# A change to a kernel

A Trainium2 kernel in Tile. Each change is traced through the code before it is run; then its result is given, and at the end why.

## The inputs

From the reference program:

~~~python
D_MODEL = 1024
BATCH = 1
SEQ = 1024
DEPTH = 2
DEC_BATCH = 8
DEC_SEQ = 1
PAST_LEN = 8192
PAGE_SIZE = 128
A_WIDTH = D_MODEL * 3 // 8
A_DK = 64
A_DV = 64
A_HEADS = A_WIDTH // A_DK
B_WIDTH = D_MODEL * 3 // 8
B_DV = 64
B_HEADS = B_WIDTH // B_DV
B_DK = B_DV // 2
B_QK = B_HEADS * B_DK
GLA_RANK = 16
GLA_TAU = 16.0
C_WIDTH = D_MODEL - A_WIDTH - B_WIDTH
C_GROUP = 16
C_GROUPS = C_WIDTH // C_GROUP
C_STATE = 64
MIX_WIDTH = A_WIDTH + B_WIDTH + C_WIDTH
CHUNK = 64
NORM_EPS = 1e-6
IN_SIZES = (A_WIDTH, A_WIDTH, A_WIDTH, A_WIDTH, B_QK, B_QK, B_WIDTH, B_WIDTH, GLA_RANK, C_WIDTH, C_WIDTH)
IN_TOTAL = sum(IN_SIZES)
kernel_name = 'hymba_style_hgrn2_gla_s5_step'
_first_inputs = setup_inputs
_narrow_inputs = setup_inputs
~~~

The reference program's inputs, by name, type and shape:

~~~text
x_prompt: float32 [1, 1024, 1024]
x_sample: float32 [8, 1, 1024]
state_hgrn: float32 [2, 8, 6, 64, 64]
state_gla: float32 [2, 8, 6, 32, 64]
state_s5_re: float32 [2, 8, 16, 64]
state_s5_im: float32 [2, 8, 16, 64]
norm_g: float32 [2, 1024]
w_in: float32 [2, 1024, 3216]
hg_lb_logits: float32 [2, 384]
hg_norm_g: float32 [2, 384]
gla_w2: float32 [2, 16, 192]
gla_b2: float32 [2, 192]
gla_norm_g: float32 [2, 384]
s5_A_re: float32 [2, 16, 64]
s5_A_im: float32 [2, 16, 64]
s5_B_re: float32 [2, 16, 64, 16]
s5_B_im: float32 [2, 16, 64, 16]
s5_C_re: float32 [2, 16, 16, 64]
s5_C_im: float32 [2, 16, 16, 64]
s5_D: float32 [2, 256]
s5_log_dt: float32 [2, 16]
s5_w_glu: float32 [2, 256, 256]
s5_b_glu: float32 [2, 256]
w_out: float32 [2, 1024, 1024]
final_norm_g: float32 [1024]
~~~

## The kernel

This version passes the check below. Parts that the changes do not touch are left out, as marked.

~~~python
import math
from contextlib import ExitStack, contextmanager
import concourse.bass as bass
import concourse.tile as tile
from concourse import mybir
from concourse._compat import with_exitstack
F32 = mybir.dt.float32
F32R = mybir.dt.float32r
I8 = mybir.dt.int8
AF = mybir.ActivationFunctionType
ALU = mybir.AluOpType
P = 128
NL = 2
T = 1024
ND = 8
NT = T + ND
KD = 8
BLK = [(0, 384), (384, 384), (768, 264)]
EPS = 1e-6
LASTU = 2
RANGE = 42.0
FLOOR = -44.0
PI = 3.14159265358979
MAGIC = 12582912.0
C1, C2, C3 = 6.28125, 0.0019350051879882812, 3.019915981956753e-07
V_NG, V_HG, V_GG, V_B2, V_BG, V_LR, V_LI, V_DT, V_FG, V_LB, V_N = 0, 8, 11, 14, 16, 18, 26, 34, 42, 50, 56
NSLOT = 16
PU, PT, PV, PX, PY, PG = 1, 4, 0, 0, 1, 1
SCALE = [(range(8), ((0, 4), (4, 8))), ((0, 1, 2, 3, 4), ((5, 8), (0, 2), (2, 5))), ((0, 1), ((2, 5), (5, 8), (0, 2)))]
@with_exitstack
def tile_hybrid_step(ctx: ExitStack, tc: tile.TileContext, a: dict, nl=NL, limit=RANGE):
    nc = tc.nc
    V, S, G, TE, SY = nc.vector, nc.scalar, nc.gpsimd, nc.tensor, nc.sync
    cst = ctx.enter_context(tc.tile_pool(name="cst", bufs=1))
    lay = ctx.enter_context(tc.tile_pool(name="lay", bufs=1))
    big = ctx.enter_context(tc.tile_pool(name="big", bufs=1))
    slots = ctx.enter_context(tc.tile_pool(name="slots", bufs=1))
    wp = ctx.enter_context(tc.tile_pool(name="wp", bufs=1))
    tp = ctx.enter_context(tc.tile_pool(name="tp", bufs=1))
    ps = ctx.enter_context(tc.tile_pool(name="ps", bufs=1, space=bass.MemoryType.PSUM))
    dram = ctx.enter_context(tc.tile_pool(name="dram", bufs=1, space=bass.MemoryType.DRAM))
    free = [f"s{i}" for i in range(NSLOT)]
    LARGE = free[:6]
    owner = {}
    cnt = [0]
    def nm(s):
        cnt[0] += 1
        return f"{s}_{cnt[0]}"
    def alloc(name, shape, dt=F32):
        assert free, f"no slot for {name}: " + str(sorted(owner.values()))
        large = math.prod(shape[1:]) > NT
        t = next((t for t in free if (t in LARGE) == large or not wide[0]), None) or next(t for t in free if not large)
        free.remove(t)
        owner[t] = name
        x = slots.tile(shape, dt, tag=t, name=nm(name), padded_shape=None)
        tag_of[id(x)] = t
        keep.append(x)
        return x
    tag_of = {}
    keep = []
    wide = [False]
    def release(x):
        t = tag_of.pop(id(x))
        del owner[t]
        free.append(t)
    def psum(tag, shape=(P, 512), dt=F32):
        n = {"g": 2, "att": 1, "o": 2, "aux": 2}[tag]
        return ps.tile(list(shape), dt, tag=tag, bufs=n, name=nm("ps_" + tag))
    def tmp(tag, shape, dt=F32, bufs=1):
        return tp.tile(list(shape), dt, tag=tag, bufs=bufs, name=nm(tag))
    threads = []
    def tick():
        for th in list(threads):
            try:
                next(th)
            except StopIteration:
                threads.remove(th)
    def spawn(gen):
        threads.append(gen)
        return gen
    def need(n, large=0):
        while len(free) < n + large or sum(t in LARGE for t in free) < large:
            yield
    def room(n=1):
        for _ in range(4000):
            if len(free) >= n:
                return
            tick()
        raise AssertionError("slots: " + str(sorted(owner.values())))
    def pause(n):
        for _ in range(n):
            yield
    class Lock:
        def __init__(self):
            self.held = False
        def take(self):
            while self.held:
                yield
            self.held = True
        def give(self):
            self.held = False
    core_lock, dec_lock = Lock(), Lock()
    decodes = [0]
    def drain_decode(n):
        while decodes[0] < n:
            tick()
    def drain(th):
        while th in threads:
            tick()
    def act(out, in_, func, **kw):
        return S.activation(out=out, in_=in_, func=func, **kw)
    @contextmanager
    def foreign():
        with tc.manual_schedule(engines={mybir.EngineType.Activation}):
            yield
            S.preload_act_table_set("natural_log_exp_and_others")
    def mm(out, lhsT, rhs, start=True, stop=True):
        TE.matmul(out=out, lhsT=lhsT, rhs=rhs, start=start, stop=stop)
    ident = cst.tile([P, P], F32, name="ident")
    maskA = cst.tile([P, 64], I8, name="maskA")
    maskB = cst.tile([P, P], I8, name="maskB")
    maskD = cst.tile([P, P], I8, name="maskD")
    ones = cst.tile([P, P], F32, name="ones")
    V.memset(ones, 1.0)
    obd = cst.tile([P, P], F32R, name="obd")
# ... lines 126 to 129 left out
    zero = cst.tile([P, 1], F32, name="zero")
    V.memset(zero, 0.0)
    epsc = cst.tile([P, 1], F32, name="epsc")
    V.memset(epsc, EPS)
    atts = [cst.tile([P, 2, 2, P], F32, name=f"atts{i}") for i in range(2)]
    hh = big.tile([P, KD, NT], F32R, name="hh")
    def blocks(dt):
        return [big.tile([P, KD, n], dt, tag=f"lo{b}", name=nm("lo")) for b, (o, n) in enumerate(BLK)]
    lo = []
    x1d = dram.tile([P, KD, NT], F32, name="x1d")
    lv = {}
    def load_layer(l):
        vec = lay.tile([P, V_N], F32, tag="vec", bufs=2, name=nm("vec"))
        SY.dma_start(out=vec, in_=a["vec"][l])
        lv["vec"] = vec
    rn = big.tile([P, NT], F32, name="rn")
    def rstd(pr, b):
        o, n = BLK[b]
        r = rn[:, o:o + n]
        t = tmp("sl", [P, 512], F32R).bitcast(F32)[:, :n]
        act(out=r, in_=pr, func=AF.Ln, scale=1.0 / 1024.0, bias=epsc)
        act(out=r, in_=r, func=AF.Exp, scale=-0.5)
        V.tensor_tensor(out=t, in0=r, in1=r, op=ALU.mult)
        V.scalar_tensor_tensor(out=t, in0=pr, scalar=1024.0 * EPS, in1=t, op0=ALU.add, op1=ALU.mult)
        V.tensor_scalar(out=t, in0=t, scalar1=-0.5 / 1024.0, scalar2=1.5, op0=ALU.mult, op1=ALU.add)
        V.tensor_tensor(out=r, in0=r, in1=t, op=ALU.mult)
    def parts(x, k, b, vec):
        o, n = BLK[b]
        g = vec[:, V_NG + k:V_NG + k + 1]
        act(out=hh[:, k, o:o + n], in_=x, func=AF.Copy, scale=g)
        V.scalar_tensor_tensor(out=lo[b][:, k, :], in0=x, scalar=g, in1=hh[:, k, o:o + n].bitcast(F32),
                               op0=ALU.mult, op1=ALU.subtract)
    def first_parts(vec):
# ... lines 163 to 174 left out
        SY.dma_start(out=ident, in_=a["c_ident"])
        return xs
    def first_norm(xs, b):
        o, n = BLK[b]
# ... lines 179 to 190 left out
    class WStream:
        def __init__(self):
            self.q = []
            self.ready = {}
            self.loaded = 0
            self.split = 0
            self.raw = {}
        def push(self, src, dest=None):
            self.q.append((src, dest))
            return len(self.q) - 1
        def load(self, upto):
            while self.loaded <= min(upto, 2 * len(self.q) - 1):
                i, h = divmod(self.loaded, 2)
                r = wp.tile([P, 4, P], F32, tag="raw", bufs=2, name=nm("raw"))
                SY.dma_start(out=r, in_=self.q[i][0][:, 4 * h:4 * h + 4, :])
                self.raw[self.loaded] = r
                self.loaded += 1
        def do_split(self, upto, eng=None):
            while self.split <= min(upto, 4 * len(self.q) - 1):
# ... lines 210 to 214 left out
                if dest is None:
                    wh = wp.tile([P, 2, P], F32R, tag="wh", bufs=6, name=nm("wh"))
                    wl = wp.tile([P, 2, P], F32R, tag="wl", bufs=6, name=nm("wl"))
# ... lines 218 to 226 left out
        def get(self, i, k):
            self.do_split(4 * i + k // 2)
            wh, wl = self.ready[4 * i + k // 2]
            return wh[:, k % 2, :], wl[:, k % 2, :]
    W = WStream()
    def gemm_tile(i, blocks, rhs, evac, last=True, ks=range(KD), banks="ggg"):
        for b in blocks:
            o, n = BLK[b]
# ... lines 235 to 249 left out
    def hrhs(k, b):
        o, n = BLK[b]
        return hh[:, k, o:o + n], lo[b][:, k, :]
    flags = cst.tile([P, 32], F32, name="flags")
    V.memset(flags, 0.0)
    fin = cst.tile([P, 2], F32, name="fin")
    ok = cst.tile([1, 1], mybir.dt.int32, name="ok")
    fcol = [0]
    def flag_min(x2d, scale):
        c = fcol[0]
        fcol[0] += 1
        p0 = x2d.shape[0]
        V.tensor_reduce(out=flags[:p0, c:c + 1], in_=x2d, axis=mybir.AxisListType.X, op=ALU.min)
        if scale != 1.0:
            V.tensor_scalar(out=flags[:p0, c:c + 1], in0=flags[:p0, c:c + 1], scalar1=scale, scalar2=None, op0=ALU.mult)
    def softplus_neg(out, x, scale=1.0):
        act(out=out, in_=x, func=AF.Ln, scale=scale, bias=ones[:x.shape[0], 0:1])
    def sigmoid(out, z):
        act(out=out, in_=z, func=AF.Exp, scale=-1.0)
        softplus_neg(out, out)
        act(out=out, in_=out, func=AF.Exp, scale=-1.0)
    def cmul(e, dr, di, ar, ai, br, bi, t):
        e.tensor_tensor(out=dr, in0=ar, in1=br, op=ALU.mult)
        e.tensor_tensor(out=t, in0=ai, in1=bi, op=ALU.mult)
        e.tensor_tensor(out=dr, in0=dr, in1=t, op=ALU.subtract)
        e.tensor_tensor(out=di, in0=ar, in1=bi, op=ALU.mult)
        e.tensor_tensor(out=t, in0=ai, in1=br, op=ALU.mult)
        e.tensor_tensor(out=di, in0=di, in1=t, op=ALU.add)
    def series(i):
        return (-1.0) ** (i // 2) / math.factorial(i)
    def s5_prep(l, d):
        vec = lv["vec"]
        s5w = lay.tile([P, 4, 8, 16], F32, tag="s5w", name=nm("s5w"))
        SY.dma_start(out=s5w, in_=a["s5w"][l])
        sm = lay.tile([P, 16, 8], F32, tag="sm", name=nm("sm"))
        x0 = lay.tile([P, 2, 8, 8], F32, tag="x0", name=nm("x0"))
        SY.dma_start(out=x0, in_=a["x0"][l])
        pw = lay.tile([P, 2, 9, 8], F32, tag="pw", name=nm("pw"))
        pv = lay.tile([P, 2, 7, 8], F32, tag="pv", name=nm("pv"))
        bb = lay.tile([P, 2, 8, 16], F32, tag="bb", name=nm("bb"))
        cbd = lay.tile([P, 2, 4, 32], F32, tag="cbd", name=nm("cbd"))
        G.memset(cbd, 0.0)
        so = lay.tile([P, 2, 8, 8], F32, tag="so", name=nm("so"))
        lr, li, ldt = (vec[:, c:c + 8] for c in (V_LR, V_LI, V_DT))
        dt, ld, th, mag, m8, n, r, sn, cs, t1, t2, rd, cr, ci = (sm[:, i] for i in range(14))
        act(out=dt, in_=ldt, func=AF.Exp)
        V.tensor_tensor(out=ld, in0=lr, in1=dt, op=ALU.mult)
        V.tensor_tensor(out=th, in0=li, in1=dt, op=ALU.mult)
        act(out=mag, in_=ld, func=AF.Exp)
        act(out=m8, in_=ld, func=AF.Exp, scale=8.0)
        V.tensor_scalar(out=n, in0=th, scalar1=1.0 / (2 * PI), scalar2=MAGIC, op0=ALU.mult, op1=ALU.add)
        V.tensor_scalar(out=n, in0=n, scalar1=MAGIC, scalar2=None, op0=ALU.subtract)
        V.scalar_tensor_tensor(out=r, in0=n, scalar=-C1, in1=th, op0=ALU.mult, op1=ALU.add)
        V.scalar_tensor_tensor(out=r, in0=n, scalar=-C2, in1=r, op0=ALU.mult, op1=ALU.add)
        V.scalar_tensor_tensor(out=r, in0=n, scalar=-C3, in1=r, op0=ALU.mult, op1=ALU.add)
        V.tensor_scalar(out=r, in0=r, scalar1=3.1415925, scalar2=-3.1415925, op0=ALU.min, op1=ALU.max)
        yield
        V.tensor_scalar(out=r, in0=r, scalar1=0.25, scalar2=None, op0=ALU.mult)
        V.tensor_tensor(out=n, in0=r, in1=r, op=ALU.mult)
# ... lines 309 to 312 left out
        V.scalar_tensor_tensor(out=sn, in0=sn, scalar=1.0, in1=r, op0=ALU.add, op1=ALU.mult)
        V.tensor_scalar(out=cs, in0=cs, scalar1=1.0, scalar2=None, op0=ALU.add)
        for _ in range(2):
# ... lines 316 to 320 left out
        V.tensor_tensor(out=ar, in0=mag, in1=cs, op=ALU.mult)
        V.tensor_tensor(out=ai, in0=mag, in1=sn, op=ALU.mult)
        V.tensor_tensor(out=t1, in0=lr, in1=lr, op=ALU.mult)
        V.tensor_tensor(out=t2, in0=li, in1=li, op=ALU.mult)
        V.tensor_tensor(out=t1, in0=t1, in1=t2, op=ALU.add)
        V.reciprocal(out=rd, in_=t1)
        V.tensor_scalar(out=n, in0=ar, scalar1=-1.0, scalar2=None, op0=ALU.add)
        V.tensor_tensor(out=t1, in0=n, in1=lr, op=ALU.mult)
        V.tensor_tensor(out=t2, in0=ai, in1=li, op=ALU.mult)
        V.tensor_tensor(out=t1, in0=t1, in1=t2, op=ALU.add)
        V.tensor_tensor(out=cr, in0=t1, in1=rd, op=ALU.mult)
        V.tensor_tensor(out=t1, in0=ai, in1=lr, op=ALU.mult)
        V.tensor_tensor(out=t2, in0=n, in1=li, op=ALU.mult)
        V.tensor_tensor(out=t1, in0=t1, in1=t2, op=ALU.subtract)
        V.tensor_tensor(out=ci, in0=t1, in1=rd, op=ALU.mult)
# ... lines 336 to 348 left out
        def unit(ur, ui):
            V.tensor_tensor(out=t1, in0=ur, in1=ur, op=ALU.mult)
            V.tensor_tensor(out=t2, in0=ui, in1=ui, op=ALU.mult)
            V.tensor_tensor(out=t1, in0=t1, in1=t2, op=ALU.add)
            V.tensor_scalar(out=t1, in0=t1, scalar1=-0.5, scalar2=1.5, op0=ALU.mult, op1=ALU.add)
            V.tensor_tensor(out=ur, in0=ur, in1=t1, op=ALU.mult)
            V.tensor_tensor(out=ui, in0=ui, in1=t1, op=ALU.mult)
# ... lines 356 to 370 left out
    def s5_thread(l, dd, usd, udd, ud, st, s5w, x0, pw, pv, bb, cbd, so, m8):
        sp = lay.tile([P, 2, 8], F32, tag="sp", name=nm("sp"))
        sd = lay.tile([P, 2, 4, 8], F32, tag="sd", name=nm("sd"))
        t512 = tmp("t512", [P, 512])
        st["yk"] = []
        for hf in range(2):
# ... lines 377 to 380 left out
            U = alloc("s5U", [P, 8, 136])
# ... lines 382 to 387 left out
            E_ = alloc("s5E", [P, 2, 4, P])
# ... lines 389 to 399 left out
            PB = alloc("s5PB", [P, 2, 4, P])
# ... lines 401 to 467 left out
            W_ = alloc("s5W", [P, 2, 4, P])
# ... lines 469 to 498 left out
            O_ = alloc("s5O", [P, 2, 4, P])
# ... lines 500 to 528 left out
            ysd = dram.tile([8, 16, 8, P], F32, name=nm("ysd"))
            ydd = dram.tile([P, 8], F32, name=nm("ydd"))
# ... lines 531 to 547 left out
    def prep(l):
        s5["d"] = {}
        s5["th"] = spawn(s5_prep(l, s5["d"]))
    def layer(l, slow=False):
# ... lines 552 to 563 left out
        w2 = lay.tile([96, 192], F32R, tag="w2", name=nm("w2"))
        act(out=w2, in_=w2r, func=AF.Copy)
        V.tensor_tensor(out=w2[64:96], in0=w2r[64:96], in1=w2[64:96].bitcast(F32), op=ALU.subtract)
        dd = lay.tile([16, 16], F32, tag="dd", name=nm("dd"))
        SY.dma_start(out=dd, in_=a["dd"][l])
        UC0, VB0, QB0, KB0, QK1, VA0, F0, Q0, ZC0, ZB0, ZA0 = 0, 2, 5, 6, 7, 8, 11, 12, 20, 17, 22
        usd = dram.tile([2, P, 8, P], F32, name=nm("usd"))
        udd = dram.tile([2, P, 8], F32, name=nm("udd"))
        vdd = dram.tile([8, 768], F32, name=nm("vdd"))
# ... lines 573 to 580 left out
        V.tensor_copy(out=wr[:, :, :, 0:16], in_=w3)
        V.tensor_tensor(out=wr[:, :, :, 16:32], in0=w3, in1=wr[:, :, :, 0:16].bitcast(F32), op=ALU.subtract)
        ucp = [alloc("ucp", [P, 8, P]) for _ in range(2)]
        ud = tmp("ud", [P, 2, 8])
        def ev_uc(i):
            def ev(b, p):
                o, n = BLK[b]
                m = min(n, T - o)
                ks = lambda x: x.rearrange("p (k s) -> p k s", s=8)
                V.tensor_tensor(out=ucp[i].rearrange("p s k -> p k s")[:, o // 8:(o + m) // 8, :],
                                in0=ks(p[:, :m]), in1=ks(rn[:, o:o + m]), op=ALU.mult)
                if m < n:
                    V.tensor_tensor(out=ud[:, i], in0=p[:, m:n], in1=rn[:, T:NT], op=ALU.mult)
            return ev
# ... lines 595 to 613 left out
        def start(gen):
            spawn(gen)
            while slow and threads:
                tick()
            return gen
        def ev_copy(dst):
            def f(b, p):
                o, n = BLK[b]
                V.tensor_tensor(out=dst[:, o:o + n], in0=p, in1=rn[:, o:o + n], op=ALU.mult)
            return f
# ... lines 624 to 666 left out
        def chain(*gens):
            for g in gens:
                yield from g
# ... lines 670 to 704 left out
        def values(w0, part):
            vt = big.tile([P, 3 * NT], F32, tag=f"vx{part}", name=nm("v"))[:, :3072].rearrange("p (c f) -> p c f", f=384)
            for i in range(3):
                room(1)
                f = alloc("vf", [P, NT])
                gemm_tile(wt[w0 + i], [0, 1, 2], hrhs, ev_copy(f))
                spawn(turn(vt, f, part, i))
            return vt
        def turn(vt, f, part, i):
            for h in range(2):
                p = psum("aux")
                for c in range(4):
                    t0 = (4 * h + c) * P
                    TE.transpose(out=p[:, c * P:(c + 1) * P], in_=f[:, t0:t0 + P], identity=ident)
                act(out=vt[:, 4 * h:4 * h + 4, i * P:(i + 1) * P], in_=p.rearrange("p (c f) -> p c f", f=P),
                    func=AF.Copy)
                yield
            p = psum("aux")
            TE.transpose(out=p[:8, :P], in_=f[:, T:NT], identity=ident)
            vd = tmp("vd", [8, P])
            act(out=vd, in_=p[:8, :P], func=AF.Copy)
# ... lines 726 to 728 left out
        odec = lay.tile([P, 6, 8], F32, tag="odec", name=nm("odec"))
        def decay(g, x, pr, ch, sc, plus=None):
            nch = T // ch
            for c in range(nch):
                cs = slice(c * ch, (c + 1) * ch)
                V.tensor_tensor_scan(out=g[:, cs], data0=zero[:pr].to_broadcast([pr, ch]) if plus is None else plus[:, cs],
                                     data1=x[:, cs], initial=0.0, op0=ALU.add, op1=ALU.subtract)
            yield
# ... lines 737 to 742 left out
            flag_min(bm[:, :nch], sc)
            V.tensor_tensor(out=g3, in0=g3, in1=bm[:, :nch].unsqueeze(2).to_broadcast([pr, nch, ch]), op=ALU.subtract)
            V.tensor_scalar(out=g[:, :T], in0=g[:, :T], scalar1=-RANGE / sc, scalar2=RANGE / sc, op0=ALU.max, op1=ALU.min)
            yield
            act(out=ac[:, :nch], in_=ac[:, :nch], func=AF.Exp, scale=sc)
            return ac
        def factors(s, ac, n):
            x = s[:, :64 * n].rearrange("p (v c) -> p v c", c=n)
            G.tensor_copy(out=x, in_=ac[:, :n].unsqueeze(1).to_broadcast([s.shape[0], 64, n]))
            G.memset(x[:, :, 0:1], 0.0)
        def states(s, kv, n):
            V.tensor_tensor_scan(out=s[:, :64 * n], data0=s[:, :64 * n], data1=kv[:, :64 * n], initial=0.0,
                                 op0=ALU.mult, op1=ALU.add)
        def headnorm(po, half, dst):
            sq = tmp("sq", [P, 512])
            sh = tmp("sh", [P, 512], F32R)
            sl = tmp("sl", [P, 512], F32R)
            act(out=sq, in_=po, func=AF.Square)
            act(out=sh, in_=sq, func=AF.Copy)
            V.tensor_tensor(out=sl, in0=sq, in1=sh.bitcast(F32), op=ALU.subtract)
            yield
            pn = psum("aux")
            mm(pn, obd, sh, start=True, stop=False)
            mm(pn, obd, sl, start=False, stop=True)
            rs = tmp("sq", [P, 512])
            act(out=rs, in_=pn, func=AF.Ln, scale=1.0 / 64.0, bias=epsc)
            act(out=rs, in_=rs, func=AF.Exp, scale=-0.5)
            V.tensor_tensor(out=dst[:, 512 * half:512 * half + 512], in0=po, in1=rs, op=ALU.mult)
        def decode(pr, nh, kd, f8, k8, q8, head0, u0, sin, sout):
            yield from dec_lock.take()
            qbd = tmp("qbd", [P, 8, 32])[:pr]
            G.memset(qbd, 0.0)
            for h in range(nh):
                V.tensor_copy(out=qbd[h * kd:(h + 1) * kd, :, h], in_=q8[h * kd:(h + 1) * kd, :])
            sbs = []
            for b0 in (0, 4):
                sb = tmp("dS", [P, 4, 64], bufs=2)[:pr]
                vb = tmp("dV", [P, 4, 64])[:pr]
                SY.dma_start(out=sb, in_=sin[:, b0:b0 + 4, :])
                for h in range(nh):
                    SY.dma_start(out=vb[h * kd:(h + 1) * kd], in_=vdd[b0:b0 + 4, (head0 + h) * 64:(head0 + h) * 64 + 64]
                                 .unsqueeze(0).to_broadcast([kd, 4, 64]))
                yield
                G.tensor_tensor(out=sb, in0=sb, in1=f8[:, b0:b0 + 4].unsqueeze(2).to_broadcast([pr, 4, 64]), op=ALU.mult)
                G.tensor_tensor(out=vb, in0=vb, in1=k8[:, b0:b0 + 4].unsqueeze(2).to_broadcast([pr, 4, 64]), op=ALU.mult)
                G.tensor_tensor(out=sb, in0=sb, in1=vb, op=ALU.add)
                yield
                SY.dma_start(out=sout[:, b0:b0 + 4, :], in_=sb)
                sbs.append(sb)
            yield
            po = psum("aux")
            for i, sb in enumerate(sbs):
                for b in range(4):
                    mm(po[32 * b:32 * b + 32, 64 * i:64 * i + 64], qbd[:, 4 * i + b, :], sb[:, b, :])
            stg = tmp("dV", [P, 4, 64]).rearrange("p a b -> p (a b)")[:, :P]
            act(out=stg, in_=po[:, :P], func=AF.Copy)
            po = psum("aux")
            TE.transpose(out=po[:, :P], in_=stg, identity=ident)
            stg = tmp("dO", [P, 4, 4])[:, :nh]
            act(out=stg, in_=po[:, :P].rearrange("p (b h) -> p h b", h=32)[:, :nh], func=AF.Copy)
            for h in range(nh):
                u, hf = divmod(h, 2)
                for i in range(2):
                    SY.dma_start(out=odec[64 * hf:64 * hf + 64, u0 + u, 4 * i:4 * i + 4], in_=stg[64 * i:64 * i + 64, h, :])
            dec_lock.give()
            decodes[0] += 1
        def inputs_a(s1, s2, qs, x):
            with foreign():
                act(out=s2, in_=s1, func=AF.Sigmoid, scale=-1.0)
                act(out=s1, in_=s1, func=AF.Sigmoid)
                act(out=x, in_=qs, func=AF.Sigmoid)
            V.tensor_tensor(out=qs, in0=qs, in1=x, op=ALU.mult)
        def unit_a(j, s1, s2, qs):
# ... lines 816 to 829 left out
            q8 = tmp("q8", [P, 8], bufs=6)
            d = slice(T, NT)
            act(out=k8, in_=s1[:, d], func=AF.Exp, scale=-1.0)
            if l == 0:
# ... lines 834 to 854 left out
            yield
            kt, qt = s2, qs
            yield from core_lock.take()
            yield from need(1)
            ktm = alloc("ktm", [P, 8, P])
            for h in range(2):
                p = psum("aux")
                for i in range(4):
                    t0 = 512 * h + P * i
                    TE.transpose(out=p[:, i * P:(i + 1) * P], in_=kt[:, t0:t0 + P], identity=ident)
                act(out=ktm[:, 4 * h:4 * h + 4, :].rearrange("p a b -> p (a b)"), in_=p, func=AF.Copy)
                yield
            Sp = tmp("Sp", [P, 1024])
            factors(Sp, ac, 16)
            S3 = Sp.rearrange("p (v c) -> p c v", c=16)
            yield from need(1)
            on = alloc("onorm", [P, NT])
            po = None
            asb = {}
            def kv():
                p = [psum("aux").rearrange("p (c v) -> p c v", v=64) for _ in range(2)]
                for c in range(16):
                    pr_, par = divmod(c, 2)
                    for h in range(2):
                        mm(p[par][64 * h:64 * h + 64, pr_, :], ktm[64 * par:64 * par + 64, pr_, 64 * h:64 * h + 64],
                           vA[64 * par:64 * par + 64, pr_, (2 * j + h) * 64:(2 * j + h) * 64 + 64])
                x = on[:, :T].rearrange("p (v k r) -> p r k v", k=8, r=2)
                for par in range(2):
                    V.tensor_tensor(out=x[:, par], in0=p[par], in1=ac.rearrange("p (k r) -> p r k", r=2)[:, par]
                                    .unsqueeze(2).to_broadcast([P, 8, 64]), op=ALU.mult)
                states(Sp, on, 16)
            def att(qd):
                p = psum("att", (P, 2, 512))
                for pp in range(2):
                    for par in range(2):
                        t0 = (4 * qd + 2 * pp + par) * 64
                        for h in range(2):
                            mm(p[64 * par:64 * par + 64, h, pp * 64:pp * 64 + 64], kt[64 * h:64 * h + 64, t0:t0 + 64],
                               qt[64 * h:64 * h + 64, t0:t0 + 64])
                d = atts[qd % 2]
                for par in range(2):
                    r = slice(64 * par, 64 * par + 64)
                    V.copy_predicated(out=d[r, :, :, 64 * par:64 * par + 64],
                                      mask=maskA[r].unsqueeze(1).unsqueeze(1).to_broadcast([64, 2, 2, 64]),
                                      data=p[r, :, :P].rearrange("p h (a t) -> p h a t", a=2))
            def oo(qd, po):
                d = atts[qd % 2]
                for pp in range(2):
                    pair = 2 * qd + pp
                    t0 = (pair % 4) * P
                    for h in range(2):
                        ph = slice(64 * h, 64 * h + 64)
                        mm(po[ph, t0:t0 + P], vA[:, pair, (2 * j + h) * 64:(2 * j + h) * 64 + 64], d[:, h, pp, :],
                           start=True, stop=False)
                    for c in (2 * pair, 2 * pair + 1):
                        t1 = (c % 8) * 64
                        for h in range(2):
                            ph = slice(64 * h, 64 * h + 64)
                            if c:
                                mm(po[ph, t1:t1 + 64], S3[ph, c - 1, :], qt[ph, c * 64:c * 64 + 64],
                                   start=False, stop=(c % 2 == 1))
            if j == 0:
                for x in atts:
                    G.memset(x[0:64, :, :, 64:P], 0.0)
            kv()
            att(0)
            yield
            onorm[j] = on
            po = psum("o")
            oo(0, po)
            att(1)
            yield
            oo(1, po)
            yield from headnorm(po, 0, on)
            release(ktm)
            att(2)
            sfin = tmp("sfin", [P, 64], bufs=2)
            G.tensor_copy(out=sfin, in_=S3[:, 15])
            SY.dma_start(out=a["hg_p"][l, :, j], in_=sfin)
            yield
            po = psum("o")
            oo(2, po)
            att(3)
            yield
            oo(3, po)
            release(kt)
            release(qt)
            yield from headnorm(po, 1, on)
            core_lock.give()
        def unit_b(ti, s, q, k):
            nh = 4 if ti == 0 else 2
            pr = nh * 32
            h0 = 4 * ti
            f8 = tmp("f8", [P, 8], bufs=6)[:pr]
            k8 = tmp("k8", [P, 8], bufs=6)[:pr]
# ... lines 950 to 952 left out
            V.tensor_scalar(out=q8, in0=q[:pr, T:NT], scalar1=32.0 ** -0.5, scalar2=None, op0=ALU.mult)
            spawn(decode(pr, nh, 32, f8, k8, q8, 6 + h0, 3 + 2 * ti, a[f"gl_in{ti}"][l], a[f"gl_out{ti}"][l]))
            yield from need(1)
            ep = alloc("ep", [pr, T])
# ... lines 957 to 967 left out
            for h in range(2):
                p = psum("aux")
                for i in range(4):
                    t0 = 512 * h + P * i
                    TE.transpose(out=p[:, i * pr:(i + 1) * pr], in_=k[:pr, t0:t0 + P], identity=ident[:pr, :pr])
                act(out=ktm[:, 4 * h:4 * h + 4, :].rearrange("p a b -> p (a b)"), in_=p[:, :4 * pr], func=AF.Copy)
                yield
            Sp = tmp("Sp", [P, 1024])[:pr]
            factors(Sp, ac, 8)
            S3 = Sp[:, :512].rearrange("p (v c) -> p c v", c=8)
            yield from need(1)
            on = alloc("onorm", [P, NT])
            p = psum("aux").rearrange("p (c v) -> p c v", v=64)
            for c in range(8):
                for h in range(nh):
                    mm(p[32 * h:32 * h + 32, c, :], ktm[:, c, 32 * h:32 * h + 32],
                       vB[:, c, (h0 + h) * 64:(h0 + h) * 64 + 64])
            V.tensor_tensor(out=on[:pr, :512].rearrange("p (v c) -> p c v", c=8), in0=p[:pr],
                            in1=ac[:, :8].unsqueeze(2).to_broadcast([pr, 8, 64]), op=ALU.mult)
            states(Sp, on[:pr], 8)
            sfin = tmp("sfin", [P, 64], bufs=2)[:pr]
            G.tensor_copy(out=sfin, in_=S3[:, 7])
            SY.dma_start(out=a[f"gl_p{ti}"][l], in_=sfin)
            release(ktm)
            yield
            seq = [(hp, c) for hp in range(nh // 2) for c in range(4)]
            def att(i):
                hp, c2 = seq[i]
                p = psum("att", (P, 2, 512))
                for cc in range(2):
                    t0 = (2 * c2 + cc) * P
                    for g in range(2):
                        r0 = 32 * (2 * hp + g)
                        mm(p[:, g, cc * P:cc * P + P], k[r0:r0 + 32, t0:t0 + P], q[r0:r0 + 32, t0:t0 + P])
                V.copy_predicated(out=atts[i % 2], mask=maskB.unsqueeze(1).unsqueeze(1).to_broadcast([P, 2, 2, P]),
                                  data=p[:, :, :2 * P].rearrange("p h (a t) -> p h a t", a=2))
            def oo(i, po):
                hp, c2 = seq[i]
                d = atts[i % 2]
                for cc in range(2):
                    c = 2 * c2 + cc
                    t0 = (c % 4) * P
                    if c:
                        for g in range(2):
                            hd = 2 * hp + g
                            mm(po[64 * g:64 * g + 64, t0:t0 + P], S3[32 * hd:32 * hd + 32, c - 1, :],
                               q[32 * hd:32 * hd + 32, c * P:c * P + P], start=True, stop=False)
                    for g in range(2):
                        hd = 2 * hp + g
                        mm(po[64 * g:64 * g + 64, t0:t0 + P], vB[:, c, (h0 + hd) * 64:(h0 + hd) * 64 + 64],
                           d[:, g, cc, :], start=(c == 0), stop=True)
            att(0)
            yield
            po = None
            for i in range(len(seq)):
                hp, c2 = seq[i]
                if c2 % 2 == 0:
                    po = psum("o")
                if c2 == 0:
                    if hp:
                        yield from need(1)
                        on = alloc("onorm", [P, NT])
                    onorm[3 + 2 * ti + hp] = on
                if i + 1 < len(seq):
                    att(i + 1)
                oo(i, po)
                if c2 % 2:
                    if i == len(seq) - 1:
                        release(q)
                        release(k)
                    yield from headnorm(po, c2 // 2, on)
                else:
                    yield
            core_lock.give()
        def scan_pair(f, q, k, r0, kd, head, sel, u, sfin):
            r = slice(r0, r0 + 2 * kd)
            vx_, h0 = (vA, head) if u < 3 else (vB, head - 6)
            yield from need(3)
            on = alloc("onorm", [P, NT])
            onorm[u] = on
            kv, x = alloc("kv", [P, T]), alloc("xs", [P, T])
            po = [psum("o") for _ in range(2)]
            for v in range(64):
                p = psum("att", (P, 2, 512))
                for c in range(8):
                    for g in range(2):
                        e = (h0 + g) * 64 + v
                        mm(p[r0 + g * kd:r0 + (g + 1) * kd, c // 4, (c % 4) * P:(c % 4 + 1) * P],
                           vx_[:, c, e:e + 1].to_broadcast([P, kd]), ident)
                V.tensor_tensor(out=kv[r], in0=k[r, :T], in1=p[r].rearrange("p a b -> p (a b)"), op=ALU.mult)
                V.tensor_tensor_scan(out=x[r], data0=f[r, :T], data1=kv[r], initial=0.0, op0=ALU.mult, op1=ALU.add)
                V.tensor_copy(out=sfin[r, v:v + 1], in_=x[r, T - 1:T])
                V.tensor_tensor(out=x[r], in0=x[r], in1=q[r, :T], op=ALU.mult)
                for h in range(2):
                    mm(po[h], sel[r, 63 - v:191 - v], x[r, 512 * h:512 * h + 512], start=(v == 0), stop=(v == 63))
                yield
            release(kv)
            release(x)
            yield from headnorm(po[0], 0, on)
            yield from headnorm(po[1], 1, on)
        def scan_a(j, s1, s2, qs):
            f8, k8, q8 = (tmp(t, [P, 8], bufs=6) for t in ("f8", "k8", "q8"))
            yield from need(1)
            x = alloc("x", [P, NT])
            inputs_a(s1, s2, qs, x)
            release(x)
            if l:
                V.tensor_scalar(out=s1, in0=s1, scalar1=om1[:, j:j + 1], scalar2=lb1[:, j:j + 1], op0=ALU.mult, op1=ALU.add)
                V.tensor_scalar(out=s2, in0=s2, scalar1=om1[:, j:j + 1], scalar2=None, op0=ALU.mult)
            for d, x in ((f8, s1), (k8, s2), (q8, qs)):
                V.tensor_copy(out=d, in_=x[:, T:NT])
            spawn(decode(P, 2, 64, f8, k8, q8, 2 * j, j, a["hg_in"][l, :, j], a["hg_out"][l, :, j]))
            sfin = tmp("sfin", [P, 64], bufs=2)
            yield from scan_pair(s1, qs, s2, 0, 64, 2 * j, selA, j, sfin)
            SY.dma_start(out=a["hg_p"][l, :, j], in_=sfin)
            for x in (s1, s2, qs):
                release(x)
        def scan_b(ti, s, q, k):
            nh = 4 if ti == 0 else 2
            pr = nh * 32
            f8, k8, q8 = (tmp(t, [P, 8], bufs=6)[:pr] for t in ("f8", "k8", "q8"))
            yield from need(1)
# ... lines 1090 to 1097 left out
            for d, x in ((f8, s), (k8, k), (q8, q)):
                V.tensor_copy(out=d, in_=x[:pr, T:NT])
            spawn(decode(pr, nh, 32, f8, k8, q8, 6 + 4 * ti, 3 + 2 * ti, a[f"gl_in{ti}"][l], a[f"gl_out{ti}"][l]))
            sfin = tmp("sfin", [P, 64], bufs=2)[:pr]
            for hp in range(nh // 2):
                yield from scan_pair(s, q, k, 64 * hp, 32, 6 + 4 * ti + 2 * hp, selB, 3 + 2 * ti + hp, sfin)
            SY.dma_start(out=a[f"gl_p{ti}"][l], in_=sfin)
            for x in (s, q, k):
                release(x)
        if slow:
# ... lines 1108 to 1113 left out
            for r in range(4):
                c = 63 + 64 * (r % 2)
                V.memset(selB[32 * r:32 * r + 32, c:c + 1], 1.0)
        vB = values(VB0, 1)
        room(2)
        qb0, kb0 = alloc("qb0", [P, NT]), alloc("kb0", [P, NT])
# ... lines 1120 to 1130 left out
        vA = values(VA0, 0)
# ... lines 1132 to 1142 left out
        def split_space():
            if spare:
                return spare.pop()
            room()
            return alloc("m", [P, NT], F32R)
        cb = [slice(o, o + n) for o, n in BLK]
        def gate(w, u):
            room()
            z = alloc("z", [P, NT])
            gemm_tile(w, [0, 1, 2], hrhs, ev_copy(z))
            room()
            sg = alloc("sg", [P, NT])
            for b, c in enumerate(cb):
                V.tensor_scalar(out=z[:, c], in0=z[:, c], scalar1=FLOOR, scalar2=None, op0=ALU.max)
                sigmoid(sg[:, c], z[:, c])
                G.tensor_tensor(out=z[:, c], in0=z[:, c], in1=sg[:, c], op=ALU.mult)
            release(sg)
            return z
# ... lines 1161 to 1174 left out
        def dec_norm(units):
            n = len(units)
            u0 = units[0]
            sq = tmp("dq", [P, 6, 8])
            act(out=sq[:, :n], in_=odec[:, u0:u0 + n, :], func=AF.Square)
            pn = psum("aux")
            mm(pn[:, :8 * n], obd32, sq[:, :n].rearrange("p a b -> p (a b)"))
            act(out=sq[:, :n].rearrange("p a b -> p (a b)"), in_=pn[:, :8 * n], func=AF.Ln, scale=1.0 / 64.0, bias=epsc)
            act(out=sq[:, :n], in_=sq[:, :n], func=AF.Exp, scale=-0.5)
            for i, u in enumerate(units):
                V.tensor_tensor(out=onorm[u][:, T:NT], in0=odec[:, u, :], in1=sq[:, i, :], op=ALU.mult)
        drain(th["b0"])
        drain(th["b1"])
        vx = big.tile([P, 3, NT], F32R, tag="vx1", name=nm("vx"))
# ... lines 1189 to 1204 left out
        def mrhs(k, b):
            o, n = BLK[b]
            return mh[k][:, o:o + n], ml[k][:, o:o + n]
# ... lines 1208 to 1213 left out
        ext0 = big.tile([P, 3 * NT], F32, tag="vx0", name=nm("ext"))
# ... lines 1215 to 1224 left out
        def load_xr():
            i = len(xr)
            if i < len(order):
                m, b = order[i]
                o, n = BLK[b]
                xr[m, b] = ext0[:, i % 6 * 384:i % 6 * 384 + n]
                SY.dma_start(out=xr[m, b], in_=xsrc[:, m, o:o + n])
# ... lines 1232 to 1253 left out
        def finish(b):
            o, n = BLK[b]
            pr = psum("aux")
            mm(pr[:, :n], ones, acc[b])
            rstd(pr[:, :n], b)
        def scale(b):
            o, n = BLK[b]
            x = xl[b]
            pool, groups = SCALE[b]
            for k in sorted(range(KD), key=lambda k: k in pool):
                (G if k in pool else V).tensor_tensor(out=x[:, k], in0=x[:, k], in1=rn[:, o:o + n], op=ALU.mult)
            for k, m in groups:
                SY.dma_start(out=a["yT"][:, k:m, o:o + n], in_=x[:, k:m])
        for _ in range(6):
# ... lines 1268 to 1283 left out
    def body(slow):
# ... lines 1285 to 1287 left out
        t = cst.tile([P, 4, 3], F32, name="lbt")
        V.tensor_tensor(out=t[:, 0], in0=la, in1=lb, op=ALU.max)
        V.tensor_tensor(out=t[:, 1], in0=la, in1=t[:, 0], op=ALU.subtract)
        V.tensor_tensor(out=t[:, 2], in0=lb, in1=t[:, 0], op=ALU.subtract)
        act(out=t[:, 1:3], in_=t[:, 1:3], func=AF.Exp)
        V.tensor_tensor(out=t[:, 0], in0=t[:, 1], in1=t[:, 2], op=ALU.add)
        V.reciprocal(out=t[:, 0], in_=t[:, 0])
        V.tensor_tensor(out=t[:, 1], in0=t[:, 1], in1=t[:, 0], op=ALU.mult)
        V.tensor_tensor(out=t[:, 2], in0=t[:, 2], in1=t[:, 0], op=ALU.mult)
        V.tensor_tensor(out=t[:, 3], in0=t[:, 1], in1=t[:, 2], op=ALU.add)
        V.tensor_tensor(out=lb1, in0=t[:, 3], in1=t[:, 1], op=ALU.subtract)
        V.tensor_scalar(out=om1, in0=lb1, scalar1=-1.0, scalar2=1.0, op0=ALU.mult, op1=ALU.add)
        for l in range(nl):
            layer(l, slow)
    def masks():
        for i, m in enumerate((maskA, maskB, maskD)):
            mk = tmp("dV", [P, 4, 64]).rearrange("p a b -> p (a b)")[:, :P]
            SY.dma_start(out=mk, in_=a["c_mask"][:, i])
            V.tensor_copy(out=m, in_=mk[:, :m.shape[1]])
    lb1 = cst.tile([P, 3], F32, name="lb1")
    om1 = cst.tile([P, 3], F32, name="om1")
    body(False)
    V.tensor_scalar(out=flags, in0=flags, scalar1=-limit, scalar2=None, op0=ALU.is_ge)
    V.tensor_reduce(out=fin[:, 0:1], in_=flags, axis=mybir.AxisListType.X, op=ALU.min)
    pf = psum("aux")
    TE.transpose(out=pf[:1, :P], in_=fin[:, 0:1], identity=ident)
    V.tensor_reduce(out=fin[:1, 1:2], in_=pf[:1, :P], axis=mybir.AxisListType.X, op=ALU.min)
    V.tensor_copy(out=ok, in_=fin[:1, 1:2])
# ... lines 1316 to 1318 left out
def prepare(inp):
    import numpy as np
    f = {k: np.asarray(v) for k, v in inp.items()}
    L = NL
# ... lines 1323 to 1326 left out
    at = {}
# ... lines 1328 to 1330 left out
        at[n] = acc
        acc += s
    def cols(n, i0, n_):
        return list(range(at[n] + i0, at[n] + i0 + n_))
    full = lambda n: [cols(n, i, 128) for i in range(0, 256 if n in ("uc", "zc") else 384, 128)]
    tiles = full("uc") + full("vb") + [cols("qb", 0, 128), cols("kb", 0, 128), cols("qb", 128, 64) + cols("kb", 128, 64)]
# ... lines 1337 to 1345 left out
    per = lambda v: v.reshape(L, -1, P).transpose(0, 2, 1)
# ... lines 1347 to 1372 left out
OUTS = {
# ... lines 1374 to 1377 left out
def finish(r):
    import numpy as np
    L = NL
    y = r["yT"].transpose(2, 1, 0).reshape(NT, 1024)
    hp = r["hg_p"].transpose(0, 2, 1, 3).reshape(L, 1, 6, 64, 64)
    hs = r["hg_out"].transpose(0, 3, 2, 1, 4).reshape(L, 8, 6, 64, 64)
    gp = np.concatenate([r["gl_p0"], r["gl_p1"]], 1).reshape(L, 1, 6, 32, 64)
    gs = np.concatenate([r["gl_out0"], r["gl_out1"]], 1).transpose(0, 2, 1, 3).reshape(L, 8, 6, 32, 64)
    sp = r["s5_p"].transpose(2, 0, 3, 1).reshape(2, L, 1, 16, 64)
    ss = r["s5_out"].transpose(2, 0, 4, 3, 1).reshape(2, L, 8, 16, 64)
    out = (y[:T][None], y[T:][:, None], hp, gp, sp[0], sp[1], hs, gs, ss[0], ss[1])
    return tuple(np.ascontiguousarray(v) for v in out)
def kernel(**inputs):
# ... lines 1391 to 1396 left out
    aps = {k[3:]: nc.dram_tensor(k, v.shape, _mybir.dt.from_np(v.dtype), kind="ExternalInput").ap()
           for k, v in arrays.items()}
    for k, s in OUTS.items():
        aps[k] = nc.dram_tensor(f"out_{k}", s, F32, kind="ExternalOutput").ap()
# ... lines 1401 to 1405 left out
~~~

## The check

Each version is built for the chip and then run in the instruction-level simulator with its race detector on. The run must end, and the outputs must be finite and agree with the reference within bounds. A version can fail by a data race, a semaphore race, a deadlock, NaN or inf, wrong values, a read of memory that it has not written, or a refusal by the build. The simulator fills memory that was never written with NaN and refuses most reads of bytes that still belong to an earlier tile. Tile gives a tile its slot at its first write; tiles of one tag take their slots in the order in which the code first writes them, while other ready work may be reordered; a deadlock over slots is found when the kernel is built.

## Change 1, to the kernel above

~~~diff
--- before.py
+++ after.py
@@ -753,7 +753,7 @@
         def states(s, kv, n):
             V.tensor_tensor_scan(out=s[:, :64 * n], data0=s[:, :64 * n], data1=kv[:, :64 * n], initial=0.0,
                                  op0=ALU.mult, op1=ALU.add)
-        def headnorm(po, half, dst):
+        def headnorm(po, dst, n=512):
             sq = tmp("sq", [P, 512])
             sh = tmp("sh", [P, 512], F32R)
             sl = tmp("sl", [P, 512], F32R)
@@ -767,7 +767,8 @@
             rs = tmp("sq", [P, 512])
             act(out=rs, in_=pn, func=AF.Ln, scale=1.0 / 64.0, bias=epsc)
             act(out=rs, in_=rs, func=AF.Exp, scale=-0.5)
-            V.tensor_tensor(out=dst[:, 512 * half:512 * half + 512], in0=po, in1=rs, op=ALU.mult)
+            run = lambda x: x.rearrange("p (c t) -> p c t", t=n)
+            V.tensor_tensor(out=dst if n < 512 else run(dst), in0=run(po), in1=run(rs), op=ALU.mult)
         def decode(pr, nh, kd, f8, k8, q8, head0, u0, sin, sout):
             yield from dec_lock.take()
             qbd = tmp("qbd", [P, 8, 32])[:pr]
@@ -883,63 +884,55 @@
                     V.tensor_tensor(out=x[:, par], in0=p[par], in1=ac.rearrange("p (k r) -> p r k", r=2)[:, par]
                                     .unsqueeze(2).to_broadcast([P, 8, 64]), op=ALU.mult)
                 states(Sp, on, 16)
-            def att(qd):
+            da = [x.rearrange("p a b c -> p (a b c)").rearrange("p (h a t) -> p h a t", h=2, t=64) for x in atts]
+            def att():
                 p = psum("att", (P, 2, 512))
-                for pp in range(2):
+                for pair in range(8):
                     for par in range(2):
-                        t0 = (4 * qd + 2 * pp + par) * 64
+                        t0 = (2 * pair + par) * 64
                         for h in range(2):
-                            mm(p[64 * par:64 * par + 64, h, pp * 64:pp * 64 + 64], kt[64 * h:64 * h + 64, t0:t0 + 64],
+                            mm(p[64 * par:64 * par + 64, h, pair * 64:pair * 64 + 64], kt[64 * h:64 * h + 64, t0:t0 + 64],
                                qt[64 * h:64 * h + 64, t0:t0 + 64])
-                d = atts[qd % 2]
-                for par in range(2):
-                    r = slice(64 * par, 64 * par + 64)
-                    V.copy_predicated(out=d[r, :, :, 64 * par:64 * par + 64],
-                                      mask=maskA[r].unsqueeze(1).unsqueeze(1).to_broadcast([64, 2, 2, 64]),
-                                      data=p[r, :, :P].rearrange("p h (a t) -> p h a t", a=2))
-            def oo(qd, po):
-                d = atts[qd % 2]
-                for pp in range(2):
-                    pair = 2 * qd + pp
-                    t0 = (pair % 4) * P
-                    for h in range(2):
-                        ph = slice(64 * h, 64 * h + 64)
-                        mm(po[ph, t0:t0 + P], vA[:, pair, (2 * j + h) * 64:(2 * j + h) * 64 + 64], d[:, h, pp, :],
-                           start=True, stop=False)
-                    for c in (2 * pair, 2 * pair + 1):
-                        t1 = (c % 8) * 64
+                for i, d in enumerate(da):
+                    V.copy_predicated(out=d, mask=maskA.unsqueeze(1).unsqueeze(1).to_broadcast([P, 2, 4, 64]),
+                                      data=p[:, :, 256 * i:256 * i + 256].rearrange("p h (a t) -> p h a t", t=64))
+            def outputs(po):
+                for pair in range(8):
+                    for par in range(2):
+                        c = 2 * pair + par
                         for h in range(2):
                             ph = slice(64 * h, 64 * h + 64)
                             if c:
-                                mm(po[ph, t1:t1 + 64], S3[ph, c - 1, :], qt[ph, c * 64:c * 64 + 64],
-                                   start=False, stop=(c % 2 == 1))
+                                mm(po[par][ph, pair * 64:pair * 64 + 64], S3[ph, c - 1, :], qt[ph, c * 64:c * 64 + 64],
+                                   start=(pair == 1 - par), stop=False)
+                for pair in range(8):
+                    for par in range(2):
+                        r = slice(64 * par, 64 * par + 64)
+                        for h in range(2):
+                            mm(po[par][64 * h:64 * h + 64, pair * 64:pair * 64 + 64],
+                               vA[r, pair, (2 * j + h) * 64:(2 * j + h) * 64 + 64], da[pair // 4][r, h, pair % 4, :],
+                               start=False, stop=(pair == 7))
             if j == 0:
                 for x in atts:
-                    G.memset(x[0:64, :, :, 64:P], 0.0)
+                    G.memset(x, 0.0)
             kv()
-            att(0)
+            att()
+            yield
             yield
             onorm[j] = on
-            po = psum("o")
-            oo(0, po)
-            att(1)
-            yield
-            oo(1, po)
-            yield from headnorm(po, 0, on)
+            po = [psum("o") for _ in range(2)]
+            outputs(po)
             release(ktm)
-            att(2)
             sfin = tmp("sfin", [P, 64], bufs=2)
             G.tensor_copy(out=sfin, in_=S3[:, 15])
             SY.dma_start(out=a["hg_p"][l, :, j], in_=sfin)
             yield
-            po = psum("o")
-            oo(2, po)
-            att(3)
-            yield
-            oo(3, po)
             release(kt)
             release(qt)
-            yield from headnorm(po, 1, on)
+            x = on[:, :T].rearrange("p (c r t) -> p r c t", r=2, t=64)
+            for par in range(2):
+                yield from headnorm(po[par], x[:, par], 64)
+                yield
             core_lock.give()
         def unit_b(ti, s, q, k):
             nh = 4 if ti == 0 else 2
@@ -990,54 +983,50 @@
             SY.dma_start(out=a[f"gl_p{ti}"][l], in_=sfin)
             release(ktm)
             yield
-            seq = [(hp, c) for hp in range(nh // 2) for c in range(4)]
-            def att(i):
-                hp, c2 = seq[i]
+            seq = [(hp, hf) for hp in range(nh // 2) for hf in range(2)]
+            def att(hp, hf):
                 p = psum("att", (P, 2, 512))
-                for cc in range(2):
-                    t0 = (2 * c2 + cc) * P
+                for cc in range(4):
+                    t0 = (4 * hf + cc) * P
                     for g in range(2):
                         r0 = 32 * (2 * hp + g)
                         mm(p[:, g, cc * P:cc * P + P], k[r0:r0 + 32, t0:t0 + P], q[r0:r0 + 32, t0:t0 + P])
-                V.copy_predicated(out=atts[i % 2], mask=maskB.unsqueeze(1).unsqueeze(1).to_broadcast([P, 2, 2, P]),
-                                  data=p[:, :, :2 * P].rearrange("p h (a t) -> p h a t", a=2))
-            def oo(i, po):
-                hp, c2 = seq[i]
-                d = atts[i % 2]
-                for cc in range(2):
-                    c = 2 * c2 + cc
-                    t0 = (c % 4) * P
-                    if c:
-                        for g in range(2):
-                            hd = 2 * hp + g
-                            mm(po[64 * g:64 * g + 64, t0:t0 + P], S3[32 * hd:32 * hd + 32, c - 1, :],
-                               q[32 * hd:32 * hd + 32, c * P:c * P + P], start=True, stop=False)
+                return p
+            def mask(p):
+                for i, d in enumerate(atts):
+                    V.copy_predicated(out=d, mask=maskB.unsqueeze(1).unsqueeze(1).to_broadcast([P, 2, 2, P]),
+                                      data=p[:, :, 256 * i:256 * i + 256].rearrange("p h (a t) -> p h a t", a=2))
+            def outputs(hp, hf, po):
+                for cc in range(4):
+                    c = 4 * hf + cc
                     for g in range(2):
                         hd = 2 * hp + g
-                        mm(po[64 * g:64 * g + 64, t0:t0 + P], vB[:, c, (h0 + hd) * 64:(h0 + hd) * 64 + 64],
-                           d[:, g, cc, :], start=(c == 0), stop=True)
-            att(0)
-            yield
-            po = None
-            for i in range(len(seq)):
-                hp, c2 = seq[i]
-                if c2 % 2 == 0:
-                    po = psum("o")
-                if c2 == 0:
+                        if c:
+                            mm(po[64 * g:64 * g + 64, cc * P:cc * P + P], S3[32 * hd:32 * hd + 32, c - 1, :],
+                               q[32 * hd:32 * hd + 32, c * P:c * P + P], start=(cc == 1 - hf), stop=False)
+                for cc in range(4):
+                    for g in range(2):
+                        hd = 2 * hp + g
+                        mm(po[64 * g:64 * g + 64, cc * P:cc * P + P],
+                           vB[:, 4 * hf + cc, (h0 + hd) * 64:(h0 + hd) * 64 + 64], atts[cc // 2][:, g, cc % 2, :],
+                           start=False, stop=(cc == 3))
+            mask(att(*seq[0]))
+            yield
+            for i, (hp, hf) in enumerate(seq):
+                if hf == 0:
                     if hp:
                         yield from need(1)
                         on = alloc("onorm", [P, NT])
                     onorm[3 + 2 * ti + hp] = on
+                yield
+                po = psum("o")
+                outputs(hp, hf, po)
                 if i + 1 < len(seq):
-                    att(i + 1)
-                oo(i, po)
-                if c2 % 2:
-                    if i == len(seq) - 1:
-                        release(q)
-                        release(k)
-                    yield from headnorm(po, c2 // 2, on)
+                    mask(att(*seq[i + 1]))
                 else:
-                    yield
+                    release(q)
+                    release(k)
+                yield from headnorm(po, on[:, 512 * hf:512 * hf + 512])
             core_lock.give()
         def scan_pair(f, q, k, r0, kd, head, sel, u, sfin):
             r = slice(r0, r0 + 2 * kd)
@@ -1063,8 +1052,8 @@
                 yield
             release(kv)
             release(x)
-            yield from headnorm(po[0], 0, on)
-            yield from headnorm(po[1], 1, on)
+            yield from headnorm(po[0], on[:, :512])
+            yield from headnorm(po[1], on[:, 512:T])
         def scan_a(j, s1, s2, qs):
             f8, k8, q8 = (tmp(t, [P, 8], bufs=6) for t in ("f8", "k8", "q8"))
             yield from need(1)
~~~

### Trace

1. The hunks, in order.
- headnorm takes a ready view `dst` and `n`; the last multiply runs on 3-D views `run(po)`, `run(rs)`.
- unit_a: `da` views `atts` as [P,2,4,64]. One `att()` fills both banks of PSUM tag "att", followed by two `copy_predicated`. `outputs(po)` writes two "o" tiles, one per parity, with new start/stop flags. The memset covers all of `atts`. Releases, yields and headnorm calls move.
- unit_b: `seq` becomes (hp, hf), `att` fills 512 columns per bank, `mask` writes both `atts`, and `outputs` has `start=(cc == 1 - hf)`.
- scan_pair passes the slices `on[:, :512]` and `on[:, 512:T]`.

2. headnorm shapes. With n=512, `run(dst)`, `run(po)` and `run(rs)` are all [P,1,512]. With n=64, `x[:, par]` from "p (c r t) -> p r c t" is [P,8,64], and `run(po)` is [P,8,64]. Column block `pair` of po[par] is chunk 2·pair+par, whose tokens start at c·128+r·64. The mapping agrees. `po` is the only PSUM input of the multiply. In scan_pair, 512:T is 512 columns.

3. unit_a `att()`. The output is `p[64*par.., h, pair*64..]`; pair 7 ends at column 512, inside bank h. The row tile is h, from `kt[64*h..]`, and each h has its own bank. Every matmul has start and stop set, so nothing accumulates. For the copy i=1, columns 256..511 hold pairs 4..7 and go to `da[1][:, h, a]`, which `da[pair // 4][r, h, pair % 4]` reads back. `maskA` is [P,64], and the old code used `maskA[r]` for both halves, so the full mask fits.

4. Are the masked-out bytes of `atts` zero? `copy_predicated` leaves them alone. `G.memset(x, 0.0)` at j == 0 clears unit_b's pattern, and later j write the same positions. Going the other way, unit_b's view needs zero wherever key > query.
- Flat column = h·256 + a·128 + t in unit_b's view, and h·256 + a4·64 + t64 in unit_a's view.
- On partitions 64..127 with a4 even, unit_a now writes where (p−64) ≤ t64. In unit_b's view that is t < 64 with key p ≥ 64 > t, a masked-out position.
- The old code never wrote that quarter: `d[r, :, :, 64*par:64*par+64]`.
- If layer 1's unit_b ran on these bytes uncleared, its values would be wrong. Whether a memset of `atts` stands at the start of a layer lies in lines that are left out. The first read in layer 0 needs one somewhere, but its place is not printed. This point stays open and carries no verdict.

5. unit_a `outputs`, the written-bits. The Trainium skill, page "PSUM — Partial Sum Buffer", states that a first matmul clears the bits of the whole bank on the quadrants it writes, and that a later matmul without the flag overwrites where the bit is clear and adds where it is set.
- par=0: pair 0 has c=0 and is skipped. Pair 1 has `start=(1 == 1)` for h=0 (quadrants 0,1) and h=1 (quadrants 2,3). Pairs 2..7 overwrite on clear bits.
- par=1: pair 0 has c=1 and `start=(0 == 0)`, so the first matmul carries the flag.
- Second loop: po[0] columns 0..63 have clear bits and are overwritten, which is right for chunk 0. All other columns add.
The flags in unit_a hold.

6. Row tiles in unit_a `outputs`. In the first loop, h=0 (rows 0..63) writes partitions 0..63 and h=1 writes partitions 64..127 of the same bank. These are different quadrants, as in the old `oo`. In the second loop the row tile is par and the bank is po[par], so the two parities are separate. The crossing is between the loops: po[1] partitions 0..63 get row tile 0 in loop one and row tile 64 in loop two. The last loop-one write there is pair 7, par 1, h 0. It is followed by (7,1,1), then loop two's (0,0,0) and (0,0,1), then (0,1,0) with row tile 64 into the same bank and quadrants at other columns. For po[0] partitions 64..127, (7,0,1) on row tile 64 is followed three matmuls later by (0,0,1) on row tile 0. The PSUM page says different row tiles may not write one bank at the same time and software must synchronise them. No semaphore stands between these matmuls; queue order is all there is. A bank conflict is possible here. It depends on how far matmuls three or four places apart overlap, which the Trainium skill does not say exactly.

7. unit_b `outputs`, hf=0. The flag is `start=(cc == 1 - hf)`, that is cc == 1. cc=0 has c=0 and is skipped, cc=1 starts for g=0 and g=1, and cc=2,3 overwrite. The second loop overwrites columns 0..127 and adds on the rest. This half is right. The two g use different row tiles but write partitions 0..63 and 64..127, and the vB matmuls use all 128 rows, as before.

8. unit_b `outputs`, hf=1. Here 1 − hf = 0, so the start falls on cc == 0, where c=4 is nonzero. The first matmul per g carries the flag, cc=1..3 overwrite, and the second loop adds everywhere. Indices: `S3[.., c-1]` runs 3..6, `q` ends at 1024, `vB[:, 4*hf+cc]` ends at 7. `atts[cc // 2][:, g, cc % 2]` matches `mask`, which puts columns 256·i onward into `atts[i]`. This closes.

9. Order of `atts` uses in unit_b. `outputs(hp, hf, po)` is traced before `mask(att(*seq[i+1]))`, so the overwrite follows the readers as a tracked write-after-read. The last trip releases q and k after their final matmul.

10. Slots. Tag "o" has two slots and unit_a holds both, each read by its headnorm under `core_lock`. Tag "att" has one slot and is read within the same step. `sq` and `rs` share one tag as before. `on[:, :T]` first holds kv, is read by `states`, and is then overwritten by headnorm. `onorm[j] = on` is still set before the lock is given back. No new tile is added, so space does not change. The extra yields only shift the interleaving; "aux" tiles are each written and read without a yield between.

11. Which unit runs first? `vB = values(VB0, 1)` and `drain(th["b0"])` show the b units ahead of the a units within a layer. The memset in unit_a exists because of that order. Layer 1's b units therefore follow layer 0's a units. The printed unit_b lines hold no memset of `atts`. In the passing code unit_a's masked copies wrote only positions inside maskB's pattern: the diagonal blocks with key ≤ query. The partial memset of only the upper-right quarter shows that the lower-left quarter was relied on to stay zero through a layer's b and a units. The diff adds no clear before unit_b.

12. Weighing. The flags, indices and slots all close. Two faults remain. The row-tile crossing of step 6 would come first, in layer 0, but it is only possible and the matmuls are not adjacent. The stale attention scores of steps 4 and 11 follow on every schedule from the printed lines, unless an unprinted per-layer clear exists. Layer 1's unit_b would then add finite scores of layer 0's last unit_a for keys 64..127 against queries 0..63, and for keys above the query in the odd blocks of partitions 0..63 there is no such leak. The prompt outputs of the GLA heads in layer 1 would be finite and wrong. The forecast is wrong values, with a bank conflict second.

Verdict before the run: it gives wrong values (chance of passing: 30 in 100).

### Result

The version failed with a data race.

~~~text
PsumBankConflict: PSUM bank conflict (core 0): PE WRITE(ps_o_484_3372) and the earlier PE WRITE(ps_o_484_3372) both use PSUM bank 3, partitions 64-95, and nothing orders them: the earlier instruction is PE instruction #1692 and engine PE is only synchronized with PE instructions through #1639. PSUM collision: two Tensor Engine matmuls from different row tiles (stationary operands at SBUF partitions 64 and 0, tiling mode 64x64) write the same PSUM bank quadrant (partitions 64-127 and 64-127) without ordering. The PE array runs different row tiles of one tiling mode concurrently; on trn2 this is NRT error 1004 (PSUM_COLLISION) at 4 or more fp32 columns per matmul and silently wrong sums at 1-2 columns.
Prior Instruction I-3401 :  PE Matmult out=[dt.float32@ps_o_484_3372_set+33216:[[512, 64], [1, 64]]] in=[dt.float32@qs_402_2787_set+66944:[[1032, 64], [1, 64]], dt.float32@Sp_469_3239_set+65549:[[1024, 64], [16, 64]]] start_tensor_calc=False stop_tensor_calc=False tile_size=(64, 64) tile_position=(64, 64) 
Current Instruction I-3405 :  PE Matmult out=[dt.float32@ps_o_484_3372_set+32768:[[512, 64], [1, 64]]] in=[dt.float32@atts0_92_set+256:[[512, 64], [1, 64]], dt.float32@v_253_1925_set+64:[[3096, 64], [1, 64]]] start_tensor_calc=False stop_tensor_calc=False tile_size=(64, 64) tile_position=(0, 64) 
~~~

## Trying a fix

Step 6 found it. I-3401, stationary `S3` at partition 64, writes po[0] columns 448 onward. Four instructions later I-3405, `vA[r]` at partition 0, writes columns 0 to 63, same partitions 64-127. The mend: contract `vA` over all 128 rows against block-diagonal `atts`, as the old `oo` did.

~~~diff
--- before.py
+++ after.py
@@ -885,5 +885,4 @@
                                     .unsqueeze(2).to_broadcast([P, 8, 64]), op=ALU.mult)
                 states(Sp, on, 16)
-            da = [x.rearrange("p a b c -> p (a b c)").rearrange("p (h a t) -> p h a t", h=2, t=64) for x in atts]
             def att():
                 p = psum("att", (P, 2, 512))
@@ -894,8 +893,14 @@
                             mm(p[64 * par:64 * par + 64, h, pair * 64:pair * 64 + 64], kt[64 * h:64 * h + 64, t0:t0 + 64],
                                qt[64 * h:64 * h + 64, t0:t0 + 64])
-                for i, d in enumerate(da):
-                    V.copy_predicated(out=d, mask=maskA.unsqueeze(1).unsqueeze(1).to_broadcast([P, 2, 4, 64]),
-                                      data=p[:, :, 256 * i:256 * i + 256].rearrange("p h (a t) -> p h a t", t=64))
-            def outputs(po):
+                return p
+            def mask(p, i):
+                for u, d in enumerate(atts):
+                    o = 256 * i + 128 * u
+                    for par in range(2):
+                        r = slice(64 * par, 64 * par + 64)
+                        V.copy_predicated(out=d[r, :, :, 64 * par:64 * par + 64],
+                                          mask=maskA[r].unsqueeze(1).unsqueeze(1).to_broadcast([64, 2, 2, 64]),
+                                          data=p[r, :, o:o + P].rearrange("p h (a t) -> p h a t", a=2))
+            def outputs(po, p):
                 for pair in range(8):
                     for par in range(2):
@@ -906,21 +911,22 @@
                                 mm(po[par][ph, pair * 64:pair * 64 + 64], S3[ph, c - 1, :], qt[ph, c * 64:c * 64 + 64],
                                    start=(pair == 1 - par), stop=False)
-                for pair in range(8):
-                    for par in range(2):
-                        r = slice(64 * par, 64 * par + 64)
-                        for h in range(2):
-                            mm(po[par][64 * h:64 * h + 64, pair * 64:pair * 64 + 64],
-                               vA[r, pair, (2 * j + h) * 64:(2 * j + h) * 64 + 64], da[pair // 4][r, h, pair % 4, :],
-                               start=False, stop=(pair == 7))
+                for i in range(2):
+                    mask(p, i)
+                    for pair in range(4 * i, 4 * i + 4):
+                        d = atts[pair // 2 % 2]
+                        for par in range(2):
+                            for h in range(2):
+                                mm(po[par][64 * h:64 * h + 64, pair * 64:pair * 64 + 64],
+                                   vA[:, pair, (2 * j + h) * 64:(2 * j + h) * 64 + 64],
+                                   d[:, h, pair % 2, 64 * par:64 * par + 64], start=False, stop=(pair == 7))
             if j == 0:
                 for x in atts:
                     G.memset(x, 0.0)
             kv()
-            att()
             yield
             yield
             onorm[j] = on
             po = [psum("o") for _ in range(2)]
-            outputs(po)
+            outputs(po, att())
             release(ktm)
             sfin = tmp("sfin", [P, 64], bufs=2)
~~~

Each output quadrant now sees one 64-row tile plus full-row matmuls, a mix that the passing `oo` already used. The off-diagonal quarters of `atts` stay zero, so the layer-1 leak feared in steps 4 and 11 is ruled out too. The "att" tile is used up in one step, and no tile is added. The remaining risks are the second masking round, changed scheduling and slots in unprinted threads; a pass is likely. Chance of passing: 84 in 100.

The patched version passed the check.

The run confirms that full-row `vA` against block-diagonal `atts` cures the fault under this check; the patched version was not run on a chip. It gives up the packed `da` view and the 64-row contractions of `vA`, and `att()` now comes after both yields. The second masking round waits for the first four pairs' matmuls. The forecast's "stay zero" is loose: `unit_b` writes the upper-right quarter, and `G.memset(x, 0.0)` at j == 0 clears it.

## Why change 1 failed

Row tiles of one tiling mode run concurrently, as the message says, and the Trainium skill, page "PSUM — Partial Sum Buffer", leaves it to software to order their writes to one bank quadrant. Before the change, `oo` read `vA[:, pair, ...]` over all 128 rows, so each quadrant met only one 64-row tile. A chip would be harmed wherever these 64-column writes overlap (not run).

The trace in hindsight. Step 6 found the reported pair but discounted it: "It depends on how far matmuls three or four places apart overlap". Step 12 added "only possible and the matmuls are not adjacent". Both weighed the distance as if it could protect. The check fails unordered accesses, and the printed loops hold no wait between the two row tiles. The failure was therefore certain from the printed lines, and it lay in layer 0, ahead of anything in layer 1.

Step 6 also miscounted: "three matmuls later" is four, as in the po[1] crossing.

Step 4 said that stale `atts` "carries no verdict", yet steps 11 and 12 built the forecast on it. The failing run stopped before it could show such values, and the patched version's `unit_a` writes nothing but zeros to the lower-left quarter. Whether lines left out held a clear stays open.

To carry over. When a change alters the rows that a matmul contracts over, as by cutting a 128-row stationary operand into 64-row slices, list the row tile of every matmul that writes each PSUM bank and quadrant. Two row tiles of one tiling mode on the same bank quadrant need a real wait or an explicit drain between them, unless the writes go to separate banks or quadrants, both matmuls use one row tile, or the two differ in tiling mode, as in the mend, where one of the two is contracted over all 128 rows; a few matmuls in between are not an order.
